# Hybrid mixer, attention and gated feed-forward stack over 256 tokens

A Trainium2 kernel in Tile, and a series of changes to it. Each change is traced through the code, then its result is given.

The kernel keeps 256 tokens as two tiles of 128 partitions and streams its large weight matrices through one list, `plan`, whose pieces are loaded into `raw` tiles (the first `ada_w` pieces into `raw0`) and, except for those of `ada_w`, split into `whi` and `wlo` tiles ahead of use. Each product with a split weight is three TensorE matmuls over high and low parts, accumulated in PSUM; ScalarE and VectorE evacuate, normalise and split the results, and GpSimd helps with masks and powers. `wout` and `ff` accumulate both token tiles into four `ac` banks; the last chunks of token tile 1 are deferred behind token tile 0's last matmul, so that `finish(0)` can overlap them. Dependencies between engines are tracked per tile. Slots of a tag are handed out in the order of first writes and come back after a tile's last access, and `issue_after` adds order edges on one engine.

## The inputs

The reference program's inputs, by name, type and shape:

~~~text
x: float32 [1, 256, 1024]
c: float32 [1, 1024]
ada_w: float32 [1, 1024, 6144]
ada_b: float32 [1, 6144]
norm_mix_w: float32 [1, 1024]
norm_mlp_w: float32 [1, 1024]
w_in: float32 [1, 1024, 3624]
hg_lb_logits: float32 [1, 512]
hg_onorm_w: float32 [1, 512]
cv_w: float32 [1, 31, 256]
cv_b: float32 [1, 256]
cv_ln_w: float32 [1, 256]
cv_ln_b: float32 [1, 256]
w_out: float32 [1, 1024, 1024]
mlp_w1: float32 [1, 1024, 4096]
mlp_w2: float32 [1, 4096, 1024]
final_norm_w: float32 [1024]
p_2: float32 [2, 1, 256, 256]
a_w_in_2: float32 [1, 1024, 2080]
a_q_norm_2: float32 [1, 256]
a_w_uq_2: float32 [1, 256, 768]
a_kv_norm_2: float32 [1, 256]
a_w_ukv_2: float32 [1, 256, 1024]
a_w_out_2: float32 [1, 1024, 1024]
c_w_in_2: float32 [1, 1024, 3088]
c_b_f_2: float32 [1, 16]
c_w_out_2: float32 [1, 1024, 1024]
ffn_w1_2: float32 [2, 1024, 2816]
ffn_w3_2: float32 [2, 1024, 2816]
ffn_w2_2: float32 [2, 2816, 1024]
ln1_g_2: float32 [2, 1024]
ln1_b_2: float32 [2, 1024]
ln2_g_2: float32 [2, 1024]
ln2_b_2: float32 [2, 1024]
ple_w_proj_2: float32 [2, 256, 1024]
ple_w_gate_2: float32 [2, 1024, 1024]
ple_b_gate_2: float32 [2, 1024]
~~~

## The kernel

This version passes the check below. Parts that the changes do not touch are left out, as marked.

~~~python
import math
from contextlib import ExitStack, contextmanager, nullcontext
from itertools import zip_longest
import numpy as np
import concourse.bass as bass
import concourse.tile as tile
from concourse import mybir
from concourse.masks import make_identity
F32 = mybir.dt.float32
F32R = mybir.dt.float32r
U8 = mybir.dt.uint8
AF = mybir.ActivationFunctionType
ALU = mybir.AluOpType
AX = mybir.AxisListType
PSUM = bass.MemoryType.PSUM
P = 128
T = 256
D = 1024
KT = 8
NEG = -1e30
TINY = 1e-30
ALPHA = 4.0 ** 0.25
N_MASK = 7
# ... lines 24 to 36 left out
class Net:
    def __init__(self, ctx, tc, a, out):
        self.ctx, self.tc, self.nc, self.a, self.out = ctx, tc, tc.nc, a, out
        self.const = ctx.enter_context(tc.tile_pool(name="const", bufs=1))
        self.wp = ctx.enter_context(tc.tile_pool(name="wp", bufs=1))
        self.xp = ctx.enter_context(tc.tile_pool(name="xp", bufs=1))
        self.sm = ctx.enter_context(tc.tile_pool(name="sm", bufs=4))
# ... lines 44 to 51 left out
    def nm(self, s):
        self.uid += 1
        return f"{s}_{self.uid}"
    def ps(self, ring="ps"):
        ring = self.rings.get(ring, ring)
        return self.pp.tile([P, 512], F32, tag=ring, name=self.nm(ring), bufs=self.ring_bufs)
    def psum(self, bufs, rings={}):
        self.rings = rings
        return self.tc.tile_pool(name=self.nm("psum"), bufs=bufs, space=PSUM, reuse_waits="tile")
    def side_ps(self):
        return self.ps(self.side_ring)
    def small(self, shape, tag, bufs=4, dt=F32):
        return self.sm.tile(shape, dt, tag=tag, name=self.nm(tag), bufs=bufs)
    SPLITS, RAWS, PARTS, RAWS0, EXTRA = 5, 7, 7, 8, 3
    def mat(self, name, lead):
        m = self.a[name][lead]
        return m[0] if len(m.shape) == 3 else m
    def piece(self, name, lead, r0, r1, c0, c1, split=True):
        self.plan.append((name, lead, r0, r1, c0, c1, split))
    def _load(self, i):
        name, lead, r0, r1, c0, c1, _ = self.plan[i]
        nk, n = (r1 - r0) // P, c1 - c0
        if i < self.start_pieces and name == "ada_w":
            r = self.phase.tile([P, 1024], F32, tag="raw0", name=self.nm("raw0"), bufs=self.RAWS0)[:, :nk * n]
        else:
            r = self.wp.tile([P, 1024], F32, tag="raw", name=self.nm("raw"), bufs=self.RAWS)[:, :nk * n]
# ... lines 78 to 80 left out
    def _split(self, i):
# ... lines 82 to 98 left out
        hi = pool.tile([P, 1024], F32R, tag="whi" + sfx, name=self.nm("whi"), bufs=bufs)[:, :nk * n]
        lo = pool.tile([P, 1024], F32R, tag="wlo" + sfx, name=self.nm("wlo"), bufs=bufs)[:, :nk * n]
        self.split(hi, lo, r)
        self.ready[i] = cols(hi), cols(lo)
    def weight(self, *key):
        i = self.used
        assert self.plan[i][:6] == key, (self.plan[i], key)
        self.used += 1
        self.prefetch(i + 1 + self.ahead)
        return self.ready.pop(i)
    def prefetch(self, n):
        while True:
# ... lines 111 to 116 left out
            else:
                break
    def up_keys(self, name, lead, c0, n=256):
        if n <= P:
            return [(name, lead, 0, D, c0, c0 + n)]
        return [(name, lead, r, r + 512, c0, c0 + n) for r in (0, 512)]
    def down_keys(self, name, lead, r0, n=256, c=D):
        return [(name, lead, r, r + P, 0, c) for r in range(r0, r0 + n, P)]
    def plan_all(self, keys, split=True):
        for k in keys:
            self.piece(*k, split)
    def fetch(self, keys):
        parts = [self.weight(*k) for k in keys]
        return sum((p[0] for p in parts), []), sum((p[1] for p in parts), [])
    def up_w(self, *a, **k):
        return self.fetch(self.up_keys(*a, **k))
    def down_w(self, *a, **k):
        return self.fetch(self.down_keys(*a, **k))
    def split(self, hi, lo, src):
        self.nc.scalar.copy(hi, src)
        self.nc.vector.tensor_tensor(lo, src, hi.bitcast(F32), op=ALU.subtract)
    @staticmethod
    def blocks(x, ks=range(KT)):
        return [x[0][:, k, :] for k in ks], [x[1][:, k, :] for k in ks]
    def ws(self, out, w, cols, x):
        wh, wl = w
        xh, xl = x
        mm = self.nc.tensor.matmul
        n = len(wh)
        for k in range(n):
            mm(out, wh[k][:, cols], xh[k], start=k == 0, stop=False)
            mm(out, wh[k][:, cols], xl[k], start=False, stop=False)
        for k in range(n):
            mm(out, wl[k][:, cols], xh[k], start=False, stop=k == n - 1)
    def as_(self, outs, x, ti, w, colss, st=True, sp=True):
        wh, wl = w
        xh, xl = x
        t = self.tsl(ti)
        mm = self.nc.tensor.matmul
        n = len(wh)
        for k in range(n):
            for s, xx in enumerate((xh, xl)):
                for o, c in zip(outs, colss):
                    mm(o, xx[k][:, t], wh[k][:, c], start=st and k == 0 and s == 0, stop=False)
        for k in range(n):
            for o, c in zip(outs, colss):
                last = mm(o, xh[k][:, t], wl[k][:, c], start=False, stop=sp and k == n - 1)
        return last.ins
    def rstd(self, out, var, eps, scale=1.0):
        nc = self.nc
        t = self.small([P, 1], "rs_t")
        nc.vector.tensor_scalar(t, var, scale, eps, op0=ALU.mult, op1=ALU.add)
        return nc.gpsimd.tensor_tensor(out, t, self.half, op=ALU.pow).ins
    def transpose_half(self, src, h, ring):
        p = self.ps(ring)
        for j in range(4):
            k = 4 * h + j
            self.nc.tensor.transpose(p[:, j * P:(j + 1) * P], src[:, k * P:(k + 1) * P], self.ident)
        return p.rearrange("p (k t) -> p k t", k=4)
    def tsl(self, ti):
        return slice(ti * P, (ti + 1) * P)
    def new_x(self):
        xh = self.xp.tile([P, KT, T], F32R, tag="xh", name=self.nm("xh"), bufs=2)
        xl = self.xp.tile([P, KT, T], F32R, tag="xl", name=self.nm("xl"), bufs=2)
        return xh, xl
    def square_sum(self, y):
        ss = self.small([P, 1], "n_ss")
        junk = self.big("xn", [P, D], bufs=2)
        self.nc.scalar.activation(out=junk, in_=y, func=AF.Square, accum_out=ss)
        return ss
    HALVES = (slice(0, 512), slice(512, D))
    def to_feature(self, src, ti, x, h, ring="ac"):
        ts, ks = self.tsl(ti), slice(4 * h, 4 * h + 4)
        p = self.transpose_half(src, h, ring)
        self.split(x[0][:, ks, ts], x[1][:, ks, ts], p)
    def ln_tile(self, ti, x, g, b):
        nc = self.nc
        y = self.xtok[ti]
        st = self.small([P, 2, 6], "n_st")
        for h in range(2):
            s = self.HALVES[h]
            nc.vector.scalar_tensor_tensor(y[:, s], y[:, s], ALPHA, self.acc[ti][h], op0=ALU.mult, op1=ALU.add)
            nc.vector.bn_stats(st[:, h, :], y[:, s])
        mv = self.small([P, 2], "n_mv")
        nc.vector.bn_aggr(mv, st.rearrange("p a b -> p (a b)"))
        rs = self.small([P, 1], "n_rs")
        self.rstd(rs, mv[:, 1:2], 1e-5)
        for s in self.HALVES:
            nc.vector.scalar_tensor_tensor(y[:, s], y[:, s], mv[:, 0:1], g[:, s], op0=ALU.subtract, op1=ALU.mult)
        for h in range(2):
            s = self.HALVES[h]
            nc.vector.scalar_tensor_tensor(y[:, s], y[:, s], rs, b[:, s], op0=ALU.mult, op1=ALU.add)
            self.to_feature(y, ti, x, h)
# ... lines 210 to 244 left out
    def final_norm_tile(self, ti, x, g):
        rs = self.gated_residual(ti, 1)
        y = self.xtok[ti]
        for h in range(2):
            s = self.HALVES[h]
            self.nc.vector.scalar_tensor_tensor(y[:, s], y[:, s], rs, g[:, s], op0=ALU.mult, op1=ALU.mult)
            self.to_feature(y, ti, x, h)
    def load_vectors(self):
        nc, a = self.nc, self.a
        c = self.const
        self.ident = c.tile([P, P], F32, name="ident")
        make_identity(nc, self.ident)
        self.half = c.tile([P, 1], F32, name="half")
        nc.vector.memset(self.half, -0.5)
        self.ones = c.tile([P, P], F32, name="ones")
        nc.vector.memset(self.ones, 1.0)
        self.eps6 = c.tile([P, 1], F32, name="eps6")
        nc.vector.memset(self.eps6, 1e-6)
        self.sel = c.tile([P, P], F32, name="sel")
        nc.gpsimd.memset(self.sel, 0.0)
        for g in range(4):
            nc.gpsimd.memset(self.sel[32 * g:32 * g + 1, :], 1.0)
        self.group([("c", 8)], "vecs0", nc.sync)()
    def group(self, items, name, queue):
        nc = self.nc
        rows = self.phase.tile([P, P], F32, tag="vrows", name=self.nm("vrows"), bufs=2)
        r = 0
        pos = {}
        for key, n in items:
            ap = self.a[key]
            ap = ap.rearrange("a b -> (a b)") if len(ap.shape) == 2 else ap
            queue.dma_start(out=rows[r:r + n, :], in_=ap.rearrange("(r f) -> r f", f=P))
            pos[key] = r
            r += n
        def finish():
            p = self.ps()
            nc.tensor.transpose(p[:, :r], rows[:r, :], self.ident[:r, :r])
            t = self.const.tile([P, r], F32, name=name)
            nc.vector.tensor_copy(t, p[:, :r])
            for key, n in items:
                self.v[key] = t[:, pos[key]:pos[key] + n]
        return finish
    def more_vectors(self):
        nc, a, c = self.nc, self.a, self.const
        vectors = self.group([("norm_mlp_w", 8), ("hg_onorm_w", 4), ("hg_lb_logits", 4), ("cv_b", 2), ("cv_ln_w", 2),
                              ("cv_ln_b", 2), ("a_q_norm_2", 2), ("a_kv_norm_2", 2)], "vecs2", nc.gpsimd)
        cw = self.phase.tile([P, 256], F32, name="cvrows")
        nc.gpsimd.memset(cw, 0.0)
        for j in range(4):
            n = 8 if j < 3 else 7
            nc.gpsimd.dma_start(out=cw[32 * j:32 * j + n, :], in_=a["cv_w"][0][j::4, :])
        self.rope = c.tile([P, 2, 2, 16], F32, name="rope")
        nc.gpsimd.dma_start(out=self.rope.rearrange("p a b c -> p (a b c)"), in_=a["rope"])
        m32 = self.phase.tile([P, N_MASK * 64], mybir.dt.int32, name="m32")
        nc.gpsimd.dma_start(out=m32, in_=a["masks"])
        self.bf = c.tile([16, 1], F32, name="bf")
        nc.gpsimd.dma_start(out=self.bf, in_=a["c_b_f_2"].rearrange("o f -> f o"))
        yield
        vectors()
        p = self.ps()
        for j in range(4):
            r = slice(32 * j, 32 * j + 32)
            for b in range(8):
                nc.tensor.matmul(p[r, 8 * b:8 * b + 8], cw[32 * j:32 * j + 8, 32 * b:32 * b + 32],
                                 self.ident[32 * j:32 * j + 8, 32 * j:32 * j + 8], start=True, stop=True)
        w4 = self.phase.tile([P, 64, 1], F32, name="cvw4")
        nc.vector.tensor_copy(w4.rearrange("p a b -> p (a b)"), p[:, :64])
        eye = self.phase.tile([P, 1, 32], F32, name="eye")
        for g in range(4):
            r = slice(32 * g, 32 * g + 32)
            nc.vector.tensor_copy(eye[r, 0, :], self.ident[r, r])
        self.cvs = self.xp.tile([P, 64, 32], F32, tag="rows", name="cvs", bufs=1)
        nc.gpsimd.tensor_tensor(self.cvs, eye.to_broadcast([P, 64, 32]), w4.to_broadcast([P, 64, 32]), op=ALU.mult)
        self.mask = c.tile([P, N_MASK, 64], U8, name="masks")
        with self.tc.issue_after(self.last_f):
            nc.vector.tensor_copy(self.mask.rearrange("p a b -> p (a b)"), m32)
        self.mlamask = c.tile([P, 3 * P], F32, name="mlamask")
        nc.gpsimd.memset(self.mlamask, 0.0)
        self.carry = c.tile([P, 3 * P], F32, name="carry")
        nc.gpsimd.memset(self.carry, 1.0)
        for ti in range(2):
            n = P * (ti + 1)
            e = self.COLS[ti].stop
            nc.gpsimd.memset(self.mlamask[0:64, e - 64:e], NEG)
            t = self.carry[:, self.COLS[ti]]
            nc.gpsimd.affine_select(out=t, in_=t, pattern=[[-1, n]], compare_op=ALU.is_gt, fill=0.0,
                                    base=ti * P - 1, channel_multiplier=1)
        self.rep = c.tile([32, P], F32, name="rep")
        for g in range(4):
            nc.vector.tensor_copy(self.rep[:, 32 * g:32 * g + 32], self.ident[:32, :32])
        self.lower_bound()
        yield
# ... lines 337 to 349 left out
    def together(*gens):
        for _ in zip_longest(*gens):
            pass
    def drain(self, left=0):
        while len(self.active) + len(self.sides) > left:
            self.advance()
            if not left:
                self.prefetch(min(self.splitted + 1, self.used + self.PARTS))
    def weave(self, main, steps, depth=2):
        self.depth = depth
        for _ in main:
            self.advance(steps)
    def up_units(self, w, x, p):
        for i in range(2):
            self.ws(p[:, i, :], w, slice(i * P, (i + 1) * P), x)
            if i == 0:
                yield
    def tok_units(self, w, x, p, n=256):
        for ti in range(2):
            self.as_([p[:, ti, :]], x, ti, w, [slice(0, n)])
            if ti == 0:
                yield
    def bank(self, n=256, ring="ps"):
        return self.ps(ring)[:, :2 * n].rearrange("p (c t) -> p c t", c=2)
    def big(self, tag, shape, dt=F32, bufs=1):
        return self.phase.tile(shape, dt, tag=tag, name=self.nm(tag), bufs=bufs)
    def ada(self):
# ... lines 377 to 381 left out
        self.cb = c.tile([P, 8, 32], F32, name="cb")
        nc.vector.tensor_copy(self.cb, ca.unsqueeze(2).to_broadcast([P, 8, 32]))
        self.modc = c.tile([P, 4, 8], F32, name="modc")
    def plan_ada(self, m, q):
        self.plan_all(self.up_keys("ada_w", 0, m * D + q * 256), False)
    def ada_piece(self, m, q):
        nc = self.nc
        w = sum((self.weight(*k) for k in self.up_keys("ada_w", 0, m * D + q * 256)), [])
        p = self.ps()
        for k in range(8):
            g = k % 4
            nc.tensor.matmul(p[32 * g:32 * g + 32, :256], self.cb[:, k, :], w[k], start=k < 4, stop=k >= 4)
        s = self.small([P, 256], "ada_s", bufs=2)
        self.ada_copy = nc.scalar.copy(s, p[:, :256]).ins
        yield
        if m in (2, 5):
            o = self.grow[:, m // 3, q * 256:(q + 1) * 256]
            nc.tensor.matmul(p[:, 256:512], self.sel, s, start=True, stop=True)
            nc.vector.tensor_tensor(o, p[:, 256:512], o, op=ALU.add)
        else:
            for i in range(2):
                nc.tensor.matmul(p[:, 256 + i:257 + i], s[:, i * P:(i + 1) * P], self.sel[:, 0:1], start=True, stop=True)
            o = self.modc[:, {0: 0, 1: 1, 3: 2, 4: 3}[m], 2 * q:2 * q + 2]
            b = 8 * m + 2 * q
            nc.vector.tensor_tensor(o, p[:, 256:258], self.v["ada_b"][:, b:b + 2], op=ALU.add)
            if m in (1, 4):
                nw = self.v["norm_mix_w"] if m == 1 else self.v["norm_mlp_w"]
                nc.vector.scalar_tensor_tensor(o, o, 1.0, nw[:, 2 * q:2 * q + 2], op0=ALU.add, op1=ALU.mult)
    def gate_bias(self, m):
        self.nc.scalar.dma_start(out=self.grow[:, m // 3, :],
                                 in_=self.a["ada_b"][0][m * D:(m + 1) * D].partition_broadcast(P))
    def load_tokens(self):
        self.xtok = []
        for ti in range(2):
            t = self.xp.tile([P, D], F32, tag="xtok", name=self.nm("xtok"), bufs=2)
            self.nc.scalar.dma_start(out=t, in_=self.a["x"][0][self.tsl(ti), :])
            self.xtok.append(t)
    def first_norm(self):
        nc = self.nc
        self.xt1 = self.big("xt", [P, KT, T])
        for ti in range(2):
# ... lines 423 to 427 left out
            for h in range(2):
                nc.scalar.copy(self.xt1[:, 4 * h:4 * h + 4, self.tsl(ti)], self.transpose_half(xn, h, "ac"))
    def modulate(self, x, q):
        nc = self.nc
        xh, xl = x
        for k in (2 * q, 2 * q + 1):
            f = self.big("xf", [P, T], bufs=3)
            self.last_f = nc.vector.tensor_scalar(f, self.xt1[:, k, :], self.modc[:, 1, k:k + 1],
                                                  self.modc[:, 0, k:k + 1], op0=ALU.mult, op1=ALU.add).ins
            self.split(xh[:, k, :], xl[:, k, :], f)
    WARM = 1
    FIRST = [(2816, 296), (512, 512), (0, 512)]
    def plan_start(self):
        for m in (1, 0):
            self.plan_ada(m, 0)
        for q in range(4):
            for i, (c0, n) in enumerate(self.FIRST):
                if i < 2 and q < 3:
                    self.plan_ada(1 - i, q + 1)
                self.piece("w_in", 0, 256 * q, 256 * q + 256, c0, c0 + n)
        self.start_pieces = len(self.plan)
    def start(self):
        nc = self.nc
        z = self.big("zero", [P, 512], F32R)
        nc.vector.memset(z.bitcast(F32), 0.0)
        banks = [[self.pp.tile([P, 512], F32, tag=f"first{i}_{j}", name=f"first{i}_{j}", bufs=1)
                  for j in range(2)] for i in range(3)]
        x = self.new_x()
        self.ahead = 0
        self.together(self.ada_piece(1, 0), self.ada_piece(0, 0))
        self.ahead, first = self.SPLITS, self.ada_copy
        for q in range(4):
            self.modulate(x, q)
            if q == 1:
                more = self.more_vectors()
            if q >= 1 and q < 3:
                with self.tc.issue_after(self.norm_pow):
                    next(more)
            ada = []
            for f, ((c0, n), bk) in enumerate(zip(self.FIRST, banks)):
                self.together(*ada)
                if f < 2 and q < 3:
                    ada = [self.ada_piece(1 - f, q + 1)]
                    with self.tc.issue_after(first) if q == 0 else nullcontext():
                        next(ada[0])
                else:
                    ada = []
                with self.tc.issue_after(first) if q == 0 else nullcontext():
                    wh, wl = self.weight("w_in", 0, 256 * q, 256 * q + 256, c0, c0 + n)
                for u in range(0, n, P):
                    b, half = bk[u // 256], u % 256 // P
                    m = min(P, n - u)
                    o = b[:m, half * T:half * T + T]
                    if q == 0 and half == 0:
                        for r in range(self.WARM):
                            nc.tensor.matmul(b[:m], z[:, :m], z, start=r == 0, stop=False)
                    last = q == 3 and (half == 1 or m < P)
                    for i in range(2):
                        k = 2 * q + i
                        w = wh[i][:, u:u + m]
                        nc.tensor.matmul(o, w, x[0][:, k, :], start=False, stop=False)
                        nc.tensor.matmul(o, w, x[1][:, k, :], start=False, stop=False)
                        nc.tensor.matmul(o, wl[i][:, u:u + m], x[0][:, k, :], start=False, stop=last and i == 1)
        return x, banks
    HP = 32 + T
# ... lines 493 to 495 left out
    ADAS = [(m, q) for m in (3, 4, 2, 5) for q in range(4)]
    def plan_mix1(self):
        ada = list(self.ADAS)
        for (kind, g, c0), n in zip(self.MIX1, self.ADA1):
            self.plan_all(self.up_keys("w_in", 0, c0))
            for _ in range(n):
                self.plan_ada(*ada.pop(0))
        assert not ada
    def lower_bound(self):
# ... lines 505 to 513 left out
        self.lb = self.const.tile([P, 4], F32, name="lb")
        nc.vector.tensor_tensor(self.lb, lbe, lbe, op=ALU.subtract)
        self.lb1 = self.const.tile([P, 4], F32, name="lb1m")
# ... lines 517 to 594 left out
    def wait_for(self, *keys):
        while not all(k in self.got for k in keys):
            yield
    def convolve(self):
# ... lines 599 to 617 left out
        self.grow = self.xp.tile([P, 2, D], F32, tag="rows", name="grow", bufs=1)
# ... lines 619 to 645 left out
    def hgrn(self, g):
# ... lines 647 to 650 left out
        nc.gpsimd.memset(at, 0.0)
        def level(lv, kt, qt):
            p = self.side_ps()
            for h in range(2):
# ... lines 655 to 700 left out
        nc.scalar.copy(al, p[:, 256:].rearrange("p (h i) -> p h i", h=2))
        yield from self.wait_for(("hi", g), ("hg", g))
        o = q[:, hs, :]
        pv = self.bank(256, self.side_ring)
# ... lines 705 to 725 left out
    def dsa(self):
# ... lines 727 to 730 left out
        for ti in range(2):
# ... lines 732 to 747 left out
            for r in range(8):
# ... lines 749 to 751 left out
                if r % 2:
                    yield
            nc.vector.tensor_scalar(sc, sc, -2e38, NEG, op0=ALU.is_gt, op1=ALU.mult)
            nc.gpsimd.affine_select(out=sc, in_=sc, pattern=[[-1, n]], compare_op=ALU.is_ge, fill=NEG,
                                    base=ti * P, channel_multiplier=1)
        yield from self.wait_for(("sv", 0))
        def logits(lg, p, j):
            nc.vector.scalar_tensor_tensor(lg, p, 0.125, mask, op0=ALU.mult, op1=ALU.add)
        for hp in range(2):
            yield from self.pair(lambda j: (sq[64 * j:64 * j + 64, hp, :], sk[64 * j:64 * j + 64, hp, :]), logits,
                                 lambda j, s: sv[:, s, 64 * (2 * hp + j):64 * (2 * hp + j) + 64], mh, ml, 4 + hp)
    COLS = (slice(0, P), slice(P, 3 * P))
    def scores(self, qk):
        p = self.side_ps()
        q, k = qk
        for ti in range(2):
            self.nc.tensor.matmul(p[:, self.COLS[ti]], q[:, self.tsl(ti)], k[:, :P * (ti + 1)], start=True, stop=True)
        return p[:, :3 * P]
    def softmax(self, lg):
        nc = self.nc
        pr = self.big("sm_p", [P, 3 * P], bufs=self.pbufs)
        mx = self.small([P, 2], "sm_m")
        su = self.small([P, 2], "sm_s")
        for ti in range(2):
            c = self.COLS[ti]
            nc.vector.tensor_reduce(mx[:, ti:ti + 1], lg[:, c], axis=AX.X, op=ALU.max, negate=True)
            nc.scalar.activation(out=pr[:, c], in_=lg[:, c], func=AF.Exp, bias=mx[:, ti:ti + 1],
                                 accum_out=su[:, ti:ti + 1])
        rc = self.small([P, 2], "sm_r")
        nc.vector.reciprocal(rc, su)
        for ti in range(2):
            c = self.COLS[ti]
            nc.vector.tensor_scalar(pr[:, c], pr[:, c], rc[:, ti:ti + 1], None, op0=ALU.mult)
        return pr
    def transposed(self, pr):
# ... lines 787 to 792 left out
        return st
    def values(self, sts, v, mh, ml, kt):
        nc = self.nc
        po = self.side_ps()
        o = [po[64 * j:64 * j + 64] for j in range(2)]
        for j in range(2):
            nc.tensor.matmul(o[j][:, 0:P], v(j, 0), sts[j][:, 0:P], start=True, stop=True)
        for j in range(2):
            nc.tensor.matmul(o[j][:, P:T], v(j, 0), sts[j][:, P:2 * P], start=True, stop=False)
        for j in range(2):
            nc.tensor.matmul(o[j][:, P:T], v(j, 1), sts[j][:, 2 * P:3 * P], start=False, stop=True)
        self.split(mh[:, kt, :], ml[:, kt, :], po[:, :T])
    def pair(self, qk, logits, v, mh, ml, kt, probs=None):
        ps = [self.scores(qk(j)) for j in range(2)]
        prs = []
        for j in range(2):
            if probs is None:
                lg = self.big("lg", [P, 3 * P], bufs=2)
                logits(lg, ps[j], j)
                prs.append(self.softmax(lg))
            else:
                prs.append(probs(ps[j]))
        yield
        sts = [self.transposed(pr) for pr in prs]
        yield
        self.values(sts, v, mh, ml, kt)
    def down(self, ti, xs, w, first, last):
        return self.as_(self.acc[ti], xs, ti, w, self.HALVES, st=first, sp=last)
    def new_acc(self):
        self.acc = [[self.ps("ac"), self.ps("ac")] for _ in range(2)]
    LATE = 2, 3
    def finish(self, ti):
        with self.tc.high_priority(offset=400):
            self.finish_tile(ti)
    def wout(self, name, ms, order, extra=None):
        self.new_acc()
        n = len(order)
        late = []
        for i, k in enumerate(order):
            if i == 2 and extra:
                self.extra = extra()
            w = self.down_w(name, 0, k * 256)
            xs = self.blocks(ms, (2 * k, 2 * k + 1))
            last = self.down(0, xs, w, i == 0, i == n - 1)
            if i >= n - self.LATE[0]:
                late.append((xs, w))
            else:
                self.down(1, xs, w, i == 0, False)
        self.finish(0)
        with self.tc.issue_after(last):
            for i, (xs, w) in enumerate(late):
                self.down(1, xs, w, len(late) == n and i == 0, i == len(late) - 1)
        self.finish(1)
    def plan_wout(self, name, order):
        for k in order:
            self.plan_all(self.down_keys(name, 0, k * 256))
    def brows(self, *aps):
        t = self.xp.tile([P, 2, D], F32, tag="rows", name=self.nm("rows"), bufs=1)
        for k, ap in enumerate(aps):
            self.nc.scalar.dma_start(out=t[:, k, :], in_=ap.partition_broadcast(P))
        return [t[:, k, :] for k in range(len(aps))]
    def ff(self, n, up, name, lead):
        pend = []
        for c in range(n + 1):
            if c < n:
                cur = up(c)
            if c > 0:
                if c == 1:
                    self.new_acc()
                w = self.down_w(name, lead, (c - 1) * 256)
                last = self.down(0, prev, w, c == 1, c == n)
                if c > n - self.LATE[1]:
                    pend.append((prev, w))
                else:
                    self.down(1, prev, w, c == 1, False)
            prev = cur
        self.finish(0)
        with self.tc.issue_after(last):
            for i, (h, w) in enumerate(pend):
                self.down(1, h, w, False, i == len(pend) - 1)
        self.finish(1)
    def ff_split(self, t):
        h = self.big("ff_h", [P, 2, T], F32R, bufs=4)
        l = self.big("ff_l", [P, 2, T], F32R, bufs=4)
        self.split(h, l, t)
        return self.blocks((h, l), range(2))
    def up_pair(self, w, x):
        p = self.bank()
        for _ in self.up_units(w, x, p):
            pass
        return p
    def token_first(self, ws, x):
        ps = [self.bank() for _ in ws]
        for ti in range(2):
            for p, w in zip(ps, ws):
                self.as_([p[:, ti, :]], x, ti, w, [slice(0, 256)])
            yield ti, [p[:, ti, :] for p in ps]
# ... lines 890 to 898 left out
    def mlp(self, x):
# ... lines 900 to 907 left out
        first = self.ff_token_first(ts)
        def up(c):
            if c < 2:
                return first[c]
            p = self.up_pair(self.up_w("mlp_w1", 0, c * 256), x)
            r = self.big("ff_r", [P, 2, T], bufs=2)
            nc.scalar.activation(out=r, in_=p, func=AF.Relu)
            nc.vector.tensor_mul(r, r, p)
            return self.ff_split(r)
        self.ff(16, up, "mlp_w2", 0)
    def plan_mlp(self):
        for c in range(2):
            self.plan_all(self.up_keys("mlp_w1", 0, c * 256))
        for c in range(17):
            if 2 <= c < 16:
                self.plan_all(self.up_keys("mlp_w1", 0, c * 256))
            if c > 0:
                self.plan_all(self.down_keys("mlp_w2", 0, (c - 1) * 256))
    def swiglu(self, x, i):
        nc = self.nc
        x = self.blocks(x)
        ws = [self.up_w(n, i, 0) for n in ("ffn_w1_2", "ffn_w3_2")]
        t = self.big("ff_r", [P, 2, T], bufs=2)
        for ti, (p1, p3) in self.token_first(ws, x):
            nc.scalar.activation(out=t[:, ti, :], in_=p1, func=AF.Silu)
            nc.vector.tensor_mul(t[:, ti, :], t[:, ti, :], p3)
        first = self.ff_token_first([t])
        def up(c):
            if c == 0:
                return first[0]
            p1 = self.up_pair(self.up_w("ffn_w1_2", i, c * 256), x)
            r = self.big("ff_r", [P, 2, T], bufs=2)
            nc.scalar.activation(out=r, in_=p1, func=AF.Silu)
            p3 = self.up_pair(self.up_w("ffn_w3_2", i, c * 256), x)
            nc.vector.tensor_mul(r, r, p3)
            return self.ff_split(r)
        self.ff(11, up, "ffn_w2_2", i)
    def plan_swiglu(self, i):
        for c in range(12):
            if c < 11:
                for n in ("ffn_w1_2", "ffn_w3_2"):
                    self.plan_all(self.up_keys(n, i, c * 256))
            if c > 0:
                self.plan_all(self.down_keys("ffn_w2_2", i, (c - 1) * 256))
    MIX2 = [("sbv", 0, 1568), ("cq", 0, 0), ("kv", 0, 256), ("kr", 0, 512), ("sbq", 0, 544), ("sbk", 0, 1056),
            ("uq", 0, 0), ("sbq", 1, 800), ("ukv", 0, 0), ("sbk", 1, 1312), ("sbv", 1, 1824)]
    def plan_mix2(self):
        for kind, g, c0 in self.MIX2:
            if kind == "uq":
                self.plan_all(self.down_keys("a_w_uq_2", 0, 0, c=768))
            elif kind == "ukv":
                self.plan_all(self.down_keys("a_w_ukv_2", 0, 0))
            else:
                self.plan_all(self.up_keys("a_w_in_2", 0, c0, 32 if kind == "kr" else 256))
    def latent_tile(self, p, ti, cn):
        nc = self.nc
        ss = self.small([P, 1], "n_ss")
        nc.scalar.activation(out=cn[:, ti, :], in_=p, func=AF.Square, accum_out=ss)
        rs = self.small([P, 1], "n_rs")
        self.rstd(rs, ss, 1e-6, 1.0 / 256)
        nc.vector.tensor_scalar(cn[:, ti, :], p, rs, None, op0=ALU.mult)
    def latent(self, cn, gain, tag):
# ... lines 970 to 980 left out
        return self.blocks((ch, cl), range(2))
    def rotate(self, dst, src, hn):
        nc = self.nc
        sh = [P, hn, 16]
# ... lines 985 to 996 left out
    def mix2(self, x):
# ... lines 998 to 1000 left out
        W = "a_w_in_2"
# ... lines 1002 to 1014 left out
        for kind, g, c0 in self.MIX2[2:]:
# ... lines 1016 to 1074 left out
            yield
    def mla_pair(self, hp, qt, ktk, va, mh, ml):
        nc, big = self.nc, self.big
        sc = 96.0 ** -0.5
# ... lines 1079 to 1087 left out
        yield
        def logits(lg, p, j):
            nc.vector.scalar_tensor_tensor(lg, p, sc, self.mlamask, op0=ALU.mult, op1=ALU.add)
        yield from self.pair(lambda j: (hT[j][:, 0, :], hT[j][:, 1, :]), logits, lambda j, s: va[:, s, 2 * hp + j, :],
                             mh, ml, hp)
    def sb_pair(self, hp, sq, sk, sv, mh, ml):
        nc, big = self.nc, self.big
        def probs(z):
# ... lines 1096 to 1111 left out
    def plan_mix3(self):
        W = "c_w_in_2"
        for g in range(2):
            self.plan_all(self.up_keys(W, 0, 2048 + 256 * g))
        self.plan_all(self.up_keys(W, 0, 3072, 16))
        for g in range(4):
            for b in (0, 1024) + ((2048,) if g > 1 else ()):
                self.plan_all(self.up_keys(W, 0, b + 256 * g))
    def mix3(self, x):
        nc, big = self.nc, self.big
        W = "c_w_in_2"
# ... lines 1123 to 1135 left out
        nc.scalar.activation(out=e, in_=u, func=AF.Abs)
        nc.scalar.activation(out=e, in_=e, func=AF.Exp, scale=-1.0)
        nc.scalar.activation(out=e, in_=e, func=AF.Ln, bias=1.0)
        nc.vector.scalar_tensor_tensor(u, u, 0.0, e, op0=ALU.min, op1=ALU.subtract)
        dc = big("fx_d", [16, T])
        nc.vector.memset(e, 1.0)
        nc.vector.tensor_tensor_scan(dc, e, u, 0.0, op0=ALU.mult, op1=ALU.add)
        dtok = big("fx_dt", [P, 2, 16])
        nd = big("fx_nd", [P, 16, T])
        def decays():
            p = self.ps("ac")
            for ti in range(2):
                nc.tensor.transpose(p[:, 16 * ti:16 * ti + 16], dc[:, self.tsl(ti)], self.ident[:16, :16])
            nc.vector.tensor_copy(dtok, p[:, :32].rearrange("p (a b) -> p a b", a=2))
            nc.vector.tensor_scalar(dc, dc, -1.0, None, op0=ALU.mult)
            nc.gpsimd.dma_start(out=nd[0:1, :, :], in_=dc)
            nc.gpsimd.partition_broadcast(nd.rearrange("p h t -> p (h t)"), nd[0:1].rearrange("p h t -> p (h t)"))
        for g in range(4):
            q = big("fxq", [P, 2, T], bufs=2)
            k = big("fxk", [P, 2, T], bufs=2)
            if g > 1:
                vs.append(big("fxv", [P, 2, 256], bufs=3))
            for i, t in enumerate((q, k) + ((vs[g],) if g > 1 else ())):
                w = self.up_w(W, 0, 1024 * i + 256 * g)
                p = self.bank()
                yield from (self.tok_units if i == 2 else self.up_units)(w, x, p)
                if i == 0:
                    nc.scalar.activation(out=t, in_=p, func=AF.Copy, scale=0.125)
                else:
                    nc.scalar.copy(t, p)
                if g == 0 and i == 0:
                    decays()
                yield
            for hp in range(2):
                self.sides.append(self.fox_pair(2 * g + hp, hp, q, k, vs[g], nd, dtok, mh, ml))
            if g >= 1:
                self.drain(2)
    def fox_pair(self, kt, hp, q, k, v, nd, dtok, mh, ml):
        nc, big = self.nc, self.big
        def logits(lg, p, j):
            h = 2 * kt + j
            db = big("fx_db", [P, 3 * P], bufs=2)
            for ti in range(2):
                c = self.COLS[ti]
                nc.gpsimd.tensor_scalar(db[:, c], nd[:, h, :P * (ti + 1)], dtok[:, ti, h:h + 1], None, op0=ALU.add)
            for c in (0, 2 * P):
                nc.gpsimd.affine_select(out=db[:, c:c + P], in_=db[:, c:c + P], pattern=[[-1, P]],
                                        compare_op=ALU.is_ge, fill=NEG, base=0, channel_multiplier=1)
            nc.vector.tensor_tensor(lg, p, db, op=ALU.add)
        yield from self.pair(lambda j: (q[64 * j:64 * j + 64, hp, :], k[64 * j:64 * j + 64, hp, :]), logits,
                             lambda j, s: v[:, s, 64 * (2 * hp + j):64 * (2 * hp + j) + 64], mh, ml, kt)
    def ple_proj(self, xs, w):
        out = []
        for ti in range(2):
            o = self.big("ple_o", [P, D], bufs=2)
            for s in self.HALVES:
                p = self.ps()
                self.as_([p], xs, ti, w, [s])
                self.nc.scalar.copy(o[:, s], p)
            out.append(o)
        return out
    def plan_ple(self, i):
        for c in range(4):
            self.plan_all(self.up_keys("ple_w_gate_2", i, c * 256))
    def ple(self, x, i, pp, row):
        nc, big = self.nc, self.big
        last = i == 1
        x = self.blocks(x)
        if not last:
            nx = self.new_x()
        for h in range(2):
            ws = [self.up_w("ple_w_gate_2", i, 512 * h + 256 * c) for c in range(2)]
            for ti in range(2):
                s = self.HALVES[h]
                y = self.xtok[ti]
                p = self.ps()
                for c in range(2):
                    self.as_([p[:, 256 * c:256 * (c + 1)]], x, ti, ws[c], [slice(0, 256)])
                t = big("ff_r", [P, 512], bufs=2)
                nc.vector.tensor_add(t, p, row[:, s])
                nc.scalar.activation(out=t, in_=t, func=AF.Sigmoid)
                nc.vector.tensor_mul(t, t, pp[ti][:, s])
                nc.vector.tensor_add(y[:, s], y[:, s], t)
                if last:
                    nc.sync.dma_start(out=self.out[0][self.tsl(ti), s], in_=y[:, s])
                else:
                    self.to_feature(y, ti, nx, h)
        return None if last else nx
    @contextmanager
    def more_parts(self, name):
        self.extra_until, self.ahead = self.ends[name], self.SPLITS + self.EXTRA
        yield
        self.extra_until, self.ahead = 0, self.SPLITS
    def new_phase(self, name):
        return self.tc.tile_pool(name=name, bufs=1, reuse_waits="tile")
    def sigmoid_tables(self):
        self.tc.keep_in_program_order(self.nc.scalar.preload_act_table_set("sigmoid_and_others"))
    def exp_log_tables(self):
        self.tc.keep_in_program_order(self.nc.scalar.preload_act_table_set("natural_log_exp_and_others"))
def plan(n):
    n.plan_start()
    n.plan_mix1()
    n.plan_wout("w_out", [3, 2, 0, 1])
    n.plan_mlp()
    n.ends["mlp"] = len(n.plan)
    for i in range(2):
        if i == 0:
            n.plan_mix2()
        else:
            n.plan_mix3()
        name, order = WOUT2[i]
        n.plan_wout(name, order[:2])
        n.piece("p_2", i, 0, T, 0, 256)
        n.plan_all(n.down_keys("ple_w_proj_2", i, 0))
        n.plan_wout(name, order[2:])
        n.plan_swiglu(i)
        n.plan_ple(i)
        n.ends[f"ff{i}"] = len(n.plan)
WOUT2 = [("a_w_out_2", [2, 0, 1, 3]), ("c_w_out_2", [0, 1, 2, 3])]
def run_block1(n):
    with n.psum(1, {"ac": "ps"}) as n.pp:
        n.ring_bufs = 2
        with n.new_phase("start") as n.phase:
            n.sigmoid_tables()
            n.load_vectors()
# ... lines 1261 to 1285 left out
        def finish(ti):
            if not y:
                y.append(n.new_x())
            n.final_norm_tile(ti, y[0], fg)
# ... lines 1290 to 1292 left out
def run_layer(n, i, x):
    a = n.a
    rows = n.brows(a["ln1_g_2"][i], a["ln1_b_2"][i])
    with n.new_phase(f"mix{i + 2}") as n.phase:
# ... lines 1297 to 1300 left out
        n.drain()
        ms = n.ms
    with n.new_phase(f"ff{i}") as n.phase, n.more_parts(f"ff{i}"):
        prow = n.big("prow", [P, D])
        n.nc.scalar.dma_start(out=prow, in_=a["ple_b_gate_2"][i].partition_broadcast(P))
        x = n.new_x()
        n.finish_tile = lambda ti: n.ln_tile(ti, x, *rows)
        name, order = WOUT2[i]
        n.wout(name, ms, order, extra=lambda: (n.weight("p_2", i, 0, T, 0, 256), n.down_w("ple_w_proj_2", i, 0)))
        pp = n.ple_proj(*n.extra)
        y = []
        rows2 = n.brows(a["ln2_g_2"][i], a["ln2_b_2"][i])
        def finish(ti):
            if not y:
                y.append(n.new_x())
            n.ln_tile(ti, y[0], *rows2)
        n.finish_tile = finish
        n.swiglu(x, i)
        return n.ple(y[0], i, pp, prow)
def body(tc, a, out):
    with ExitStack() as ctx:
        n = Net(ctx, tc, a, out)
        plan(n)
        x = run_block1(n)
        x = run_layer(n, 0, x)
        run_layer(n, 1, x)
_INS = ['x', 'c', 'ada_w', 'ada_b', 'norm_mix_w', 'norm_mlp_w', 'w_in', 'hg_lb_logits', 'hg_onorm_w', 'cv_w', 'cv_b',
        'cv_ln_w', 'cv_ln_b', 'w_out', 'mlp_w1', 'mlp_w2', 'final_norm_w', 'p_2', 'a_w_in_2', 'a_q_norm_2', 'a_w_uq_2',
        'a_kv_norm_2', 'a_w_ukv_2', 'a_w_out_2', 'c_w_in_2', 'c_b_f_2', 'c_w_out_2', 'ffn_w1_2', 'ffn_w3_2',
        'ffn_w2_2', 'ln1_g_2', 'ln1_b_2', 'ln2_g_2', 'ln2_b_2', 'ple_w_proj_2', 'ple_w_gate_2', 'ple_b_gate_2']
_OUTS = [((1, 256, 1024), 'float32')]
def kernel(**inputs):
# ... lines 1333 to 1343 left out
    for name, arr in named.items():
        arrays[f"in_{name}_dram"] = arr
        args[name] = nc.dram_tensor(f"in_{name}_dram", arr.shape, _mybir.dt.from_np(arr.dtype), kind="ExternalInput").ap()
    outs = []
    for i, (shape, dtype) in enumerate(_OUTS):
        dt = _mybir.dt.from_np(_np.dtype(dtype))
        outs.append(nc.dram_tensor(f"out_{i}_dram", shape, dt, kind="ExternalOutput").ap())
# ... lines 1351 to 1356 left out
~~~

## The check

Each version is built for the chip and then run in the instruction-level simulator with its race detector on. The run must end, and the outputs must be finite and agree with the reference within bounds. A version can fail by a data race (a PSUM bank conflict among them), a semaphore race, a deadlock, NaN or inf, wrong values, a read of memory that it has not written, or a refusal by the build. The simulator fills memory that was never written with NaN and refuses most reads of bytes that still belong to an earlier tile. Tile gives a tile its slot at its first write; tiles of one tag take their slots in the order in which the code first writes them, while other ready work may be reordered; a deadlock over slots is found when the kernel is built.

## Change 1, to the kernel above

~~~diff
--- before.py
+++ after.py
@@ -479,8 +479,7 @@
                     m = min(P, n - u)
                     o = b[:m, half * T:half * T + T]
                     if q == 0 and half == 0:
-                        for r in range(self.WARM):
-                            nc.tensor.matmul(b[:m], z[:, :m], z, start=r == 0, stop=False)
+                        nc.tensor.matmul(b[:m], z[:, :m], z, start=True, stop=False)
                     last = q == 3 and (half == 1 or m < P)
                     for i in range(2):
                         k = 2 * q + i
@@ -820,7 +819,7 @@
         return self.as_(self.acc[ti], xs, ti, w, self.HALVES, st=first, sp=last)
     def new_acc(self):
         self.acc = [[self.ps("ac"), self.ps("ac")] for _ in range(2)]
-    LATE = 2, 3
+    LATE = 2, 2
     def finish(self, ti):
         with self.tc.high_priority(offset=400):
             self.finish_tile(ti)
~~~

The change replaces the `WARM` loop in `start` by one zero matmul per bank, and lowers the second entry of `LATE` from 3 to 2, so `ff` defers two chunks of token tile 1. Two things are to be checked: whether that single matmul opens each `first` bank before every `start=False` matmul into it, and whether each chunk still enters `acc[1]` exactly once, with `stop` on the last.

`WARM = 1`, so the removed loop ran once with `start=r == 0` true; the new line issues that same matmul. Each tile of `banks` is one bank of 512 fp32 columns, `u // 256` picks the bank and `u % 256 // P` its half. Half 0 comes first in each bank, so at `q == 0` the zero matmul covers all 512 columns of `b[:m]` before any `o`; only one bank has m = 40, and only its half 0 is used. The Trainium skill's PSUM page states that such a matmul clears the bank's bits and sets those it writes. The first `start=False` matmul into each `o` therefore adds onto zeros, and the later ones add to its sum.

In `ff`, `c > n - self.LATE[1]` sends c = n - 1 and c = n to `pend`, and every other c to `self.down(1, prev, w, c == 1, False)`. The branches exclude each other: 14 + 2 chunks for n = 16, 9 + 2 for n = 11. `start` falls on c == 1, and `stop` on `i == len(pend) - 1`. `pend` now holds four weight pieces and two of the four `ff_h` slots, fewer than with three chunks, so nothing new can block.

Verdict: it passes the check.

Result: the version passed the check.

## Change 2, to the kernel above

~~~diff
--- before.py
+++ after.py
@@ -820,7 +820,7 @@
         return self.as_(self.acc[ti], xs, ti, w, self.HALVES, st=first, sp=last)
     def new_acc(self):
         self.acc = [[self.ps("ac"), self.ps("ac")] for _ in range(2)]
-    LATE = 2, 3
+    LATE = 3, 2
     def finish(self, ti):
         with self.tc.high_priority(offset=400):
             self.finish_tile(ti)
~~~

The change sets `LATE` to `3, 2`, so `wout` defers three of its four chunks for token tile 1 and `ff` defers two. Two things are to be checked: whether the `whi`/`wlo` slots can hold the deferred chunks together with the `extra` pieces until `down(0)` ends, and whether the first matmul into `acc[1]` alone carries `start` and the last alone carries `stop`.

In a layer the plan lists two `wout` chunks (four pieces), then `p_2` and two `ple_w_proj_2` pieces, then two more chunks. With `LATE[0]` 3, chunk 0 is read by both `down` calls in the loop and gives back its two slots. Chunks 1 and 2 plus the three extra pieces make 2 + 2 + 3 = 7, which is `PARTS`, before chunk 3 is counted. `ple_proj` is traced outside `with self.tc.issue_after(last):`, so no edge ties it to `last`; it needs its three pieces and `ps` banks, while `new_acc` takes `ac`. It can run early and free three slots, and chunk 3 takes two. The last `down(0)` then has its operands, and the six deferred pieces wait on it alone. The first `wout` has no extra pieces and holds six.

For `acc[1]`, i = 0 is the only immediate call and passes `i == 0` as `start`. `late` has three entries, so `len(late) == n and i == 0` is false for each, and `i == len(late) - 1` sets `stop` on the third. In `ff`, c == 1 starts and the second entry of `pend` stops.

Verdict: it passes the check.

Result: the version passed the check.

## Change 3, on top of change 1

~~~diff
--- before.py
+++ after.py
@@ -133,7 +133,7 @@
     def down_w(self, *a, **k):
         return self.fetch(self.down_keys(*a, **k))
     def split(self, hi, lo, src):
-        self.nc.scalar.copy(hi, src)
+        self.last_hi = self.nc.scalar.copy(hi, src).ins
         self.nc.vector.tensor_tensor(lo, src, hi.bitcast(F32), op=ALU.subtract)
     @staticmethod
     def blocks(x, ks=range(KT)):
@@ -264,7 +264,12 @@
         nc.gpsimd.memset(self.sel, 0.0)
         for g in range(4):
             nc.gpsimd.memset(self.sel[32 * g:32 * g + 1, :], 1.0)
-        self.group([("c", 8)], "vecs0", nc.sync)()
+        self.zero = self.big("zero", [P, 512], F32R)
+        nc.vector.memset(self.zero.bitcast(F32), 0.0)
+        with self.tc.issue_after(self.group([("c", 8)], "vecs0", nc.sync)()):
+            p = self.ps()
+            for i in range(self.WARM):
+                nc.tensor.matmul(p, self.zero[:, :P], self.zero, start=i == 0, stop=i == self.WARM - 1)
     def group(self, items, name, queue):
         nc = self.nc
         rows = self.phase.tile([P, P], F32, tag="vrows", name=self.nm("vrows"), bufs=2)
@@ -278,11 +283,12 @@
             r += n
         def finish():
             p = self.ps()
-            nc.tensor.transpose(p[:, :r], rows[:r, :], self.ident[:r, :r])
+            last = nc.tensor.transpose(p[:, :r], rows[:r, :], self.ident[:r, :r])
             t = self.const.tile([P, r], F32, name=name)
             nc.vector.tensor_copy(t, p[:, :r])
             for key, n in items:
                 self.v[key] = t[:, pos[key]:pos[key] + n]
+            return last.ins
         return finish
     def more_vectors(self):
         nc, a, c = self.nc, self.a, self.const
@@ -392,7 +398,7 @@
             g = k % 4
             nc.tensor.matmul(p[32 * g:32 * g + 32, :256], self.cb[:, k, :], w[k], start=k < 4, stop=k >= 4)
         s = self.small([P, 256], "ada_s", bufs=2)
-        self.ada_copy = nc.scalar.copy(s, p[:, :256]).ins
+        nc.scalar.copy(s, p[:, :256])
         yield
         if m in (2, 5):
             o = self.grow[:, m // 3, q * 256:(q + 1) * 256]
@@ -435,7 +441,7 @@
             self.last_f = nc.vector.tensor_scalar(f, self.xt1[:, k, :], self.modc[:, 1, k:k + 1],
                                                   self.modc[:, 0, k:k + 1], op0=ALU.mult, op1=ALU.add).ins
             self.split(xh[:, k, :], xl[:, k, :], f)
-    WARM = 1
+    WARM = 12
     FIRST = [(2816, 296), (512, 512), (0, 512)]
     def plan_start(self):
         for m in (1, 0):
@@ -448,16 +454,16 @@
         self.start_pieces = len(self.plan)
     def start(self):
         nc = self.nc
-        z = self.big("zero", [P, 512], F32R)
-        nc.vector.memset(z.bitcast(F32), 0.0)
+        z = self.zero
         banks = [[self.pp.tile([P, 512], F32, tag=f"first{i}_{j}", name=f"first{i}_{j}", bufs=1)
                   for j in range(2)] for i in range(3)]
         x = self.new_x()
         self.ahead = 0
         self.together(self.ada_piece(1, 0), self.ada_piece(0, 0))
-        self.ahead, first = self.SPLITS, self.ada_copy
+        self.ahead = self.SPLITS
         for q in range(4):
             self.modulate(x, q)
+            first = self.last_hi
             if q == 1:
                 more = self.more_vectors()
             if q >= 1 and q < 3:
~~~

The change moves the zero tile into `load_vectors`, issues twelve warm-up matmuls there after the `vecs0` transpose, and takes `first` from `last_hi` instead of `ada_copy`. Two things are to be checked: whether ordering later work behind `last_hi` leaves no cycle with the pieces `modulate` needs, and whether the warm-up matmuls read a written `self.zero` and give back their PSUM slot.

`modulate` calls `split` directly for k = 2q and 2q + 1, and asks for no weight, so after `self.modulate(x, 0)` `last_hi` is the ScalarE copy into `xh[:, 1, :]`. That copy reads `f`, computed from `xt1` and from `modc` columns written by `ada_piece(1, 0)` and `ada_piece(0, 0)`. Both have run to their end in `self.together(...)` before, with `ahead` 0. The two blocks under `issue_after(first)` at `q == 0` trace the next ada piece and the `w_in` pieces, which feed only later work. Their ScalarE instructions point back to an earlier instruction that needs none of them, so the edges form no circle.

`self.zero` gets `nc.vector.memset(self.zero.bitcast(F32), 0.0)` over its full width, and the twelve matmuls read that tile, so each waits for the memset. `issue_after` places them behind the `vecs0` transpose, which reads only `rows` and `ident`. Their bank `p` has no other accessor; its `ps` slot returns after the twelfth matmul. In `start`, `z = self.zero` names the same written tile, and the single matmul per bank there does not use `WARM`.

Verdict: it passes the check.

Result: the version passed the check.

## Change 4, on top of change 2

~~~diff
--- before.py
+++ after.py
@@ -820,17 +820,15 @@
         return self.as_(self.acc[ti], xs, ti, w, self.HALVES, st=first, sp=last)
     def new_acc(self):
         self.acc = [[self.ps("ac"), self.ps("ac")] for _ in range(2)]
-    LATE = 3, 2
+    LATE = 3, 3
     def finish(self, ti):
         with self.tc.high_priority(offset=400):
             self.finish_tile(ti)
-    def wout(self, name, ms, order, extra=None):
+    def wout(self, name, ms, order):
         self.new_acc()
         n = len(order)
         late = []
         for i, k in enumerate(order):
-            if i == 2 and extra:
-                self.extra = extra()
             w = self.down_w(name, 0, k * 256)
             xs = self.blocks(ms, (2 * k, 2 * k + 1))
             last = self.down(0, xs, w, i == 0, i == n - 1)
@@ -851,9 +849,11 @@
         for k, ap in enumerate(aps):
             self.nc.scalar.dma_start(out=t[:, k, :], in_=ap.partition_broadcast(P))
         return [t[:, k, :] for k in range(len(aps))]
-    def ff(self, n, up, name, lead):
+    def ff(self, n, up, name, lead, extra=None):
         pend = []
         for c in range(n + 1):
+            if c == self.PLE_AT and extra:
+                extra()
             if c < n:
                 cur = up(c)
             if c > 0:
@@ -867,6 +867,8 @@
                     self.down(1, prev, w, c == 1, False)
             prev = cur
         self.finish(0)
+        if extra and self.PLE_AT > n:
+            extra()
         with self.tc.issue_after(last):
             for i, (h, w) in enumerate(pend):
                 self.down(1, h, w, False, i == len(pend) - 1)
@@ -923,6 +925,7 @@
                 self.plan_all(self.up_keys("mlp_w1", 0, c * 256))
             if c > 0:
                 self.plan_all(self.down_keys("mlp_w2", 0, (c - 1) * 256))
+    PLE_AT = 12
     def swiglu(self, x, i):
         nc = self.nc
         x = self.blocks(x)
@@ -941,13 +944,16 @@
             p3 = self.up_pair(self.up_w("ffn_w3_2", i, c * 256), x)
             nc.vector.tensor_mul(r, r, p3)
             return self.ff_split(r)
-        self.ff(11, up, "ffn_w2_2", i)
+        self.ff(11, up, "ffn_w2_2", i, lambda: self.ple_proj(i))
     def plan_swiglu(self, i):
-        for c in range(12):
+        for c in range(13):
+            if c == self.PLE_AT:
+                self.piece("p_2", i, 0, T, 0, 256)
+                self.plan_all(self.down_keys("ple_w_proj_2", i, 0))
             if c < 11:
                 for n in ("ffn_w1_2", "ffn_w3_2"):
                     self.plan_all(self.up_keys(n, i, c * 256))
-            if c > 0:
+            if 0 < c < 12:
                 self.plan_all(self.down_keys("ffn_w2_2", i, (c - 1) * 256))
     MIX2 = [("sbv", 0, 1568), ("cq", 0, 0), ("kv", 0, 256), ("kr", 0, 512), ("sbq", 0, 544), ("sbk", 0, 1056),
             ("uq", 0, 0), ("sbq", 1, 800), ("ukv", 0, 0), ("sbk", 1, 1312), ("sbv", 1, 1824)]
@@ -1184,8 +1190,9 @@
             nc.vector.tensor_tensor(lg, p, db, op=ALU.add)
         yield from self.pair(lambda j: (q[64 * j:64 * j + 64, hp, :], k[64 * j:64 * j + 64, hp, :]), logits,
                              lambda j, s: v[:, s, 64 * (2 * hp + j):64 * (2 * hp + j) + 64], mh, ml, kt)
-    def ple_proj(self, xs, w):
-        out = []
+    def ple_proj(self, i):
+        xs, w = self.weight("p_2", i, 0, T, 0, 256), self.down_w("ple_w_proj_2", i, 0)
+        self.plep = out = []
         for ti in range(2):
             o = self.big("ple_o", [P, D], bufs=2)
             for s in self.HALVES:
@@ -1193,7 +1200,6 @@
                 self.as_([p], xs, ti, w, [s])
                 self.nc.scalar.copy(o[:, s], p)
             out.append(o)
-        return out
     def plan_ple(self, i):
         for c in range(4):
             self.plan_all(self.up_keys("ple_w_gate_2", i, c * 256))
@@ -1244,10 +1250,7 @@
         else:
             n.plan_mix3()
         name, order = WOUT2[i]
-        n.plan_wout(name, order[:2])
-        n.piece("p_2", i, 0, T, 0, 256)
-        n.plan_all(n.down_keys("ple_w_proj_2", i, 0))
-        n.plan_wout(name, order[2:])
+        n.plan_wout(name, order)
         n.plan_swiglu(i)
         n.plan_ple(i)
         n.ends[f"ff{i}"] = len(n.plan)
@@ -1306,8 +1309,7 @@
         x = n.new_x()
         n.finish_tile = lambda ti: n.ln_tile(ti, x, *rows)
         name, order = WOUT2[i]
-        n.wout(name, ms, order, extra=lambda: (n.weight("p_2", i, 0, T, 0, 256), n.down_w("ple_w_proj_2", i, 0)))
-        pp = n.ple_proj(*n.extra)
+        n.wout(name, ms, order)
         y = []
         rows2 = n.brows(a["ln2_g_2"][i], a["ln2_b_2"][i])
         def finish(ti):
@@ -1316,7 +1318,7 @@
             n.ln_tile(ti, y[0], *rows2)
         n.finish_tile = finish
         n.swiglu(x, i)
-        return n.ple(y[0], i, pp, prow)
+        return n.ple(y[0], i, n.plep, prow)
 def body(tc, a, out):
     with ExitStack() as ctx:
         n = Net(ctx, tc, a, out)
~~~

The change moves `ple_proj`, until now called after `wout`, and its weights, until now fetched inside `wout`, into `ff`, between `finish(0)` and the deferred matmuls, and sets `LATE` to `3, 3`. Two things are to be checked: whether the `p_2` and `ple_w_proj_2` pieces can get `whi`/`wlo` slots while `pend` still holds three chunks, and whether `plan_swiglu` lists the pieces in the order in which `weight` asks for them.

In `swiglu`, n is 11 and `PLE_AT` is 12, so `c == self.PLE_AT` never occurs in the loop and `extra()` runs once, after `self.finish(0)`. `pend` then holds c = 9, 10 and 11: three chunks, six pieces, against `PARTS` = 7. `last` reads only pieces traced before `p_2`, and tiles of one tag are first written in code order, so the new pieces cannot take a slot ahead of those of these six that share their tag. The deferred matmuls wait on `last` and on their own pieces, not on `ple_proj`; where slots are short they run first and release all six. `wout` also holds six, now without three foreign pieces between its chunks. `mlp` passes no `extra`.

`plan_swiglu` runs c to 12. At c = 11 it lists only the down pieces of chunk 10, and at c = 12 `p_2` followed by `ple_w_proj_2`. `ple_proj` asks for `p_2` and then for `down_w("ple_w_proj_2", i, 0)`, right after the loop's last `down_w`. `plan_wout(name, order)` is now unbroken, as is the loop in `wout`, and `plan_ple` follows just as `n.ple` follows `n.swiglu`. Every key meets its assertion.

Verdict: it passes the check.

Result: the version passed the check.

## Change 5, on top of change 4

~~~diff
--- before.py
+++ after.py
@@ -820,7 +820,7 @@
         return self.as_(self.acc[ti], xs, ti, w, self.HALVES, st=first, sp=last)
     def new_acc(self):
         self.acc = [[self.ps("ac"), self.ps("ac")] for _ in range(2)]
-    LATE = 3, 3
+    LATE = 2, 3
     def finish(self, ti):
         with self.tc.high_priority(offset=400):
             self.finish_tile(ti)
~~~

The change lowers the first entry of `LATE` from 3 to 2, so `wout` runs two chunks of token tile 1 at once and defers two. Two things are to be checked: whether `acc[1]` gets its `start` from the immediate first chunk and its `stop` from the last deferred one, and whether the `whi`/`wlo` slots released earlier keep the order that `prefetch` and `weight` rely on.

`order` has n = 4 chunks, and `i >= n - self.LATE[0]` is now i >= 2. Chunks 0 and 1 go through `self.down(1, xs, w, i == 0, False)`, so the first passes `start` true and the second false. `late` has two entries; `len(late) == n and i == 0` compares 2 with 4 and is false for both, and `i == len(late) - 1` gives `stop` to the second. The deferred matmuls write the same `acc[1]` tiles as the immediate ones and stand after them in the code, so the tracked write-after-write dependency keeps them behind; the Trainium skill's TensorE page states that matmuls start and complete in program order. Four chunks enter `acc[1]` once each, behind one `start` per bank.

`down_w` is called once per chunk, before either `down`, and the change touches none of these calls. `used` and `prefetch` therefore walk `plan` through the same indices, and `assert self.plan[i][:6] == key` sees the same keys. Chunks 0 and 1 give back four pieces after their immediate reads; chunks 2 and 3 keep four until the deferred matmuls, against `PARTS` = 7. The last `down(0)` reads no pieces but chunk 3's two, and no deferred matmul feeds it, so no wait closes on itself.

Verdict: it passes the check.

Result: the version passed the check.

## Change 6, on top of change 4

~~~diff
--- before.py
+++ after.py
@@ -820,7 +820,7 @@
         return self.as_(self.acc[ti], xs, ti, w, self.HALVES, st=first, sp=last)
     def new_acc(self):
         self.acc = [[self.ps("ac"), self.ps("ac")] for _ in range(2)]
-    LATE = 3, 3
+    LATE = 3, 2
     def finish(self, ti):
         with self.tc.high_priority(offset=400):
             self.finish_tile(ti)
~~~

The change lowers the second entry of `LATE` from 3 to 2, so `ff` keeps two chunks of token tile 1 in `pend` while `ple_proj` is issued. Two things are to be checked: whether the chunk no longer deferred is accumulated into `acc[1]` once and before `stop`, and whether `pend`, `p_2` and `ple_w_proj_2` together fit the `whi`/`wlo` slots.

For `swiglu` n is 11, and `c > n - self.LATE[1]` becomes c > 9. The chunk handled at c = 9 now takes the else branch, `self.down(1, prev, w, c == 1, False)`, with both flags false: it adds to the sum that c = 1 started. c = 10 and c = 11 go to `pend`, where `i == len(pend) - 1` sets `stop` on the second. For `mlp` n is 16, and c = 14 moves in the same way ahead of c = 15 and c = 16. No c reaches both branches, so each chunk enters `acc[1]` once, and the deferred pair stands behind `last`, issued at c = n.

Each chunk has two pieces from `down_keys`, so `pend` holds four. `p_2` is one piece and `ple_w_proj_2` two, and 4 + 3 = 7 equals `PARTS`. The count need not even be met at one moment: the deferred matmuls wait on `last`, which reads pieces traced before `p_2`, and none of them reads a result of `ple_proj`. They can run and free four slots while `ple_proj` still waits. `wout` keeps its three deferred chunks, six pieces.

Verdict: it passes the check.

Result: the version passed the check.

## Change 7, on top of change 3

~~~diff
--- before.py
+++ after.py
@@ -766,11 +766,13 @@
             yield from self.pair(lambda j: (sq[64 * j:64 * j + 64, hp, :], sk[64 * j:64 * j + 64, hp, :]), logits,
                                  lambda j, s: sv[:, s, 64 * (2 * hp + j):64 * (2 * hp + j) + 64], mh, ml, 4 + hp)
     COLS = (slice(0, P), slice(P, 3 * P))
-    def scores(self, qk):
+    def scores(self, q, k, bias=None):
         p = self.side_ps()
-        q, k = qk
+        mm = self.nc.tensor.matmul
+        if bias:
+            mm(p[:, :3 * P], *bias, start=True, stop=False)
         for ti in range(2):
-            self.nc.tensor.matmul(p[:, self.COLS[ti]], q[:, self.tsl(ti)], k[:, :P * (ti + 1)], start=True, stop=True)
+            mm(p[:, self.COLS[ti]], q[:, self.tsl(ti)], k[:, :P * (ti + 1)], start=not bias, stop=ti == 1 or not bias)
         return p[:, :3 * P]
     def softmax(self, lg):
         nc = self.nc
@@ -808,7 +810,7 @@
             nc.tensor.matmul(o[j][:, P:T], v(j, 1), sts[j][:, 2 * P:3 * P], start=False, stop=True)
         self.split(mh[:, kt, :], ml[:, kt, :], po[:, :T])
     def pair(self, qk, logits, v, mh, ml, kt, probs=None):
-        ps = [self.scores(qk(j)) for j in range(2)]
+        ps = [self.scores(*qk(j)) for j in range(2)]
         prs = []
         for j in range(2):
             if probs is None:
@@ -1146,15 +1148,26 @@
         nc.vector.memset(e, 1.0)
         nc.vector.tensor_tensor_scan(dc, e, u, 0.0, op0=ALU.mult, op1=ALU.add)
         dtok = big("fx_dt", [P, 2, 16])
-        nd = big("fx_nd", [P, 16, T])
+        nd = big("fx_nd", [P, 3 * P], F32R)
+        nc.vector.memset(nd.bitcast(F32), 0.0)
+        pick = big("fx_pick", [P, 16], F32R)
+        nc.vector.memset(pick.bitcast(F32), 0.0)
+        for r in (0, 32):
+            nc.vector.tensor_copy(pick[r:r + 32, :], self.ident[r:r + 32, r:r + 16])
+        causal = big("fx_causal", [P, 3 * P])
+        nc.gpsimd.memset(causal, 0.0)
+        for c in (0, 2 * P):
+            nc.gpsimd.affine_select(out=causal[:, c:c + P], in_=causal[:, c:c + P], pattern=[[-1, P]],
+                                    compare_op=ALU.is_ge, fill=NEG, base=0, channel_multiplier=1)
         def decays():
             p = self.ps("ac")
             for ti in range(2):
                 nc.tensor.transpose(p[:, 16 * ti:16 * ti + 16], dc[:, self.tsl(ti)], self.ident[:16, :16])
             nc.vector.tensor_copy(dtok, p[:, :32].rearrange("p (a b) -> p a b", a=2))
-            nc.vector.tensor_scalar(dc, dc, -1.0, None, op0=ALU.mult)
-            nc.gpsimd.dma_start(out=nd[0:1, :, :], in_=dc)
-            nc.gpsimd.partition_broadcast(nd.rearrange("p h t -> p (h t)"), nd[0:1].rearrange("p h t -> p (h t)"))
+            hi = nd[0:16, P:3 * P]
+            nc.scalar.activation(out=hi, in_=dc, func=AF.Copy, scale=-1.0)
+            nc.vector.scalar_tensor_tensor(nd[32:48, P:3 * P], dc, -1.0, hi.bitcast(F32), op0=ALU.mult, op1=ALU.subtract)
+            nc.vector.tensor_copy(nd[:, 0:P], nd[:, P:2 * P])
         for g in range(4):
             q = big("fxq", [P, 2, T], bufs=2)
             k = big("fxk", [P, 2, T], bufs=2)
@@ -1172,23 +1185,19 @@
                     decays()
                 yield
             for hp in range(2):
-                self.sides.append(self.fox_pair(2 * g + hp, hp, q, k, vs[g], nd, dtok, mh, ml))
+                self.sides.append(self.fox_pair(2 * g + hp, hp, q, k, vs[g], nd, pick, causal, dtok, mh, ml))
             if g >= 1:
                 self.drain(2)
-    def fox_pair(self, kt, hp, q, k, v, nd, dtok, mh, ml):
-        nc, big = self.nc, self.big
+    def fox_pair(self, kt, hp, q, k, v, nd, pick, causal, dtok, mh, ml):
         def logits(lg, p, j):
-            h = 2 * kt + j
-            db = big("fx_db", [P, 3 * P], bufs=2)
             for ti in range(2):
                 c = self.COLS[ti]
-                nc.gpsimd.tensor_scalar(db[:, c], nd[:, h, :P * (ti + 1)], dtok[:, ti, h:h + 1], None, op0=ALU.add)
-            for c in (0, 2 * P):
-                nc.gpsimd.affine_select(out=db[:, c:c + P], in_=db[:, c:c + P], pattern=[[-1, P]],
-                                        compare_op=ALU.is_ge, fill=NEG, base=0, channel_multiplier=1)
-            nc.vector.tensor_tensor(lg, p, db, op=ALU.add)
-        yield from self.pair(lambda j: (q[64 * j:64 * j + 64, hp, :], k[64 * j:64 * j + 64, hp, :]), logits,
-                             lambda j, s: v[:, s, 64 * (2 * hp + j):64 * (2 * hp + j) + 64], mh, ml, kt)
+                self.nc.vector.scalar_tensor_tensor(lg[:, c], p[:, c], dtok[:, ti, 2 * kt + j:2 * kt + j + 1], causal[:, c],
+                                                    op0=ALU.add, op1=ALU.add)
+        def qk(j):
+            r, h = slice(64 * j, 64 * j + 64), 2 * kt + j
+            return q[r, hp, :], k[r, hp, :], (pick[:, h:h + 1].to_broadcast([P, P]), nd)
+        yield from self.pair(qk, logits, lambda j, s: v[:, s, 64 * (2 * hp + j):64 * (2 * hp + j) + 64], mh, ml, kt)
     def ple_proj(self, xs, w):
         out = []
         for ti in range(2):
~~~

The change adds the negated decay to the scores through a `pick` by `nd` matmul in `scores`, and applies `dtok` and a shared `causal` mask in `logits`. Two things are to be checked: whether the `start=False` score matmuls accumulate onto the bias over all `3 * P` columns, and whether `pick` and `nd` yield exactly head `h`'s high plus low parts, with all other rows zero.

In `scores` the bias matmul writes `p[:, :3 * P]`, 384 columns on 128 partitions, with `start=True`. The Trainium skill's PSUM page states that this sets the bits of the columns written and that a matmul without the flag adds where the bit is set. `COLS` covers columns 0 to 127 and 128 to 383, all inside, so both score matmuls add. `nd` and `pick` have `P` rows, so the bias spans the full array and is no 64-row tile beside the score matmul's; the two score matmuls of one `p` share one row tile. Pairs without a bias keep `start=True, stop=True`.

`pick` is cleared, then rows r to r + 31 copy `self.ident[r:r + 32, r:r + 16]` for r = 0 and 32, so column h holds ones at rows h and 32 + h only. `nd` is cleared too; `hi` fills rows 0 to 15 with the rounded `-dc`, and rows 32 to 47 get `-dc - hi`. Their sum is head h's negated decay. Columns 0 to 127 repeat tokens 0 to 127, matching `COLS[0]`. `dtok` adds the query's decay, and `causal` adds `NEG` above the diagonal, which `Exp` takes to zero.

Verdict: it passes the check.

Result: the version passed the check.
